# A change to a kernel

A Trainium2 kernel in Tile. Each change is traced through the code before it is run; then its result is given, and at the end why.

## The inputs

From the reference program:

~~~python
D_MODEL = 4096
BATCH = 1
SEQ = 256
DEPTH = 1
CHUNK = 64
Q_BLOCK = 128
MIX_WIDTH = D_MODEL
FOX_WIDTH = D_MODEL // 4
SSD_WIDTH = 3 * D_MODEL // 8
GDN_WIDTH = MIX_WIDTH - FOX_WIDTH - SSD_WIDTH
FOX_HEAD_DIM = 128
FOX_HEADS = FOX_WIDTH // FOX_HEAD_DIM
SSD_HEAD_DIM = 64
SSD_HEADS = SSD_WIDTH // SSD_HEAD_DIM
SSD_GROUPS = 4
SSD_HEADS_PER_GROUP = SSD_HEADS // SSD_GROUPS
SSD_STATE = 128
SSD_CONV_DIM = SSD_WIDTH + 2 * SSD_GROUPS * SSD_STATE
GDN_HEAD_DIM = 128
GDN_HEADS = GDN_WIDTH // GDN_HEAD_DIM
CONV_WIDTH = 4
EPS = 1e-6
IN_SIZES = (
    3 * FOX_WIDTH,
    FOX_HEADS,
    FOX_WIDTH,
    SSD_CONV_DIM,
    SSD_WIDTH,
    SSD_HEADS,
    3 * GDN_WIDTH,
    GDN_WIDTH,
    GDN_HEADS,
    GDN_HEADS,
)
IN_WIDTH = sum(IN_SIZES)
IN_SPLIT_POINTS = tuple(int(v) for v in np.cumsum(IN_SIZES)[:-1])
kernel_name = "hybrid_fox_ssd_gdn_parallel_heads"
_first_inputs = setup_inputs
_narrow_inputs = setup_inputs
~~~

The reference program's inputs, by name, type and shape:

~~~text
x: float32 [1, 256, 4096]
norm_w: float32 [1, 4096]
w_in: float32 [1, 4096, 14392]
w_out: float32 [1, 4096, 4096]
fox_b_f: float32 [1, 8]
fox_q_norm_w: float32 [1, 128]
fox_k_norm_w: float32 [1, 128]
fox_out_norm_w: float32 [1, 128]
ssd_conv_w: float32 [1, 4, 2560]
ssd_conv_b: float32 [1, 2560]
ssd_dt_bias: float32 [1, 24]
ssd_A_log: float32 [1, 24]
ssd_D: float32 [1, 24]
ssd_norm_w: float32 [1, 1536]
gdn_conv_w: float32 [1, 4, 4608]
gdn_dt_bias: float32 [1, 12]
gdn_A_log: float32 [1, 12]
gdn_norm_w: float32 [1, 128]
~~~

## The kernel

This version passes the check below.

~~~python
from contextlib import ExitStack
import numpy as np
import concourse.bass as bass
import concourse.tile as tile
from concourse import mybir
from concourse._compat import with_exitstack
F32 = mybir.dt.float32
F32R = mybir.dt.float32r
F16 = mybir.dt.float16
BF16 = mybir.dt.bfloat16
I32 = mybir.dt.int32
AF = mybir.ActivationFunctionType
ALU = mybir.AluOpType
AX = mybir.AxisListType
P = 128
D = 4096
T = 256
KT = 32
CK = 2
EPS = 1e-6
BIG = -1.0e30
HG = 4
FOX0, FOXF, FOXZ = 0, 3072, 3080
XS, BM, CM, SZ, SDT = 4104, 5640, 6152, 6664, 8200
GQ, GK, GV, GZ, GB, GA = 8224, 9760, 11296, 12832, 14368, 14380
NDT, NGA, NFF, NBE = 24, 12, 8, 12
NSP = NDT + NGA + NFF
NG = NSP + NBE
GATES = [(SDT, NDT), (GA, NGA), (FOXF, NFF), (GB, NBE)]
UNITS = []
for _g in range(3):
    for _n, _o in (("gq", GQ), ("gk", GK), ("gv", GV), ("gz", GZ)):
        UNITS.append((f"{_n}{_g}", _o + 512 * _g))
UNITS += [("sB", BM), ("sC", CM)]
UNITS += [(f"sx{_u}", XS + 512 * _u) for _u in range(3)]
UNITS += [(f"sz{_u}", SZ + 512 * _u) for _u in range(3)]
for _g in range(2):
    for _n, _o in (("fq", 0), ("fk", 1024), ("fv", 2048)):
        UNITS.append((f"{_n}{_g}", FOX0 + _o + 512 * _g))
UNITS += [(f"fz{_g}", FOXZ + 512 * _g) for _g in range(2)]
INW = NG + 512 * len(UNITS)
CUTS = [498] * 4 + [496] * 25
assert sum(CUTS) == INW == 14392
C_NW = 0
C_GCW = C_NW + KT
C_SCW = C_GCW + 36 * 4
C_SCB = C_SCW + 20 * 4
C_GN = C_SCB + 20
C_FQ = C_GN + 1
C_FK = C_FQ + 1
C_FO = C_FK + 1
C_SN = C_FO + 1
C_BIAS = C_SN + 12
C_ALOG = C_BIAS + NSP
C_SD = C_ALOG + NDT + NGA
NPRM = C_SD + NDT
M_ID, M_U, M_SL, M_SU = 0, 128, 256, 384
NCST = 512
LEVELS = (1, 2, 4, 8, 16, 32, 64)
def _consts():
    i = np.arange(P)
    ident = np.eye(P, dtype=np.float32)
    u = (i[:, None] <= i[None, :]).astype(np.float32)
    sl = (i[:, None] > i[None, :]).astype(np.float32)
    su = (i[:, None] < i[None, :]).astype(np.float32)
    cst = np.concatenate([ident, u, sl, su], axis=1)
    lev = np.zeros((P, len(LEVELS), P), np.float16)
    for n, b in enumerate(LEVELS):
        same = (i[:, None] // (2 * b)) == (i[None, :] // (2 * b))
        lev[:, n] = same & ((i[:, None] // b) % 2 == 0) & ((i[None, :] // b) % 2 == 1)
    return cst, lev
@with_exitstack
def tile_hybrid(ctx: ExitStack, tc: tile.TileContext, x, xT, w, wo, prm, cst, lev, out):
    nc = tc.nc
    cp = ctx.enter_context(tc.tile_pool(name="const", bufs=1))
    wp = ctx.enter_context(tc.tile_pool(name="wstream", bufs=3))
    hp = ctx.enter_context(tc.tile_pool(name="heads", bufs=1))
    sp = ctx.enter_context(tc.tile_pool(name="small", bufs=4))
    pp = ctx.enter_context(tc.tile_pool(name="psproj", bufs=3, space=bass.MemoryType.PSUM))
    ph = ctx.enter_context(tc.tile_pool(name="pshead", bufs=5, space=bass.MemoryType.PSUM))
    def r4(shape, dt=F32, name="r4"):
        return hp.tile(shape, dt, tag="r4", name=name, bufs=8)
    def t2(shape, dt=F32, name="t2"):
        return hp.tile(shape, dt, tag="t2", name=name, bufs=10)
    def h1(shape, name="h1"):
        return hp.tile(shape, F16, tag="h1", name=name, bufs=8)
    def small(n, name="sm", bufs=4):
        return sp.tile([P, n], F32, tag=f"{name}", name=name, bufs=bufs)
    def bank(name="bank"):
        return ph.tile([P, 512], F32, tag="bank", name=name)
    def v4(ap, n=4):
        return ap.rearrange("p (h c) -> p h c", h=n)
    def bc(ap, n):
        return ap.unsqueeze(2).broadcast_to([P, ap.shape[1], n])
    def mid(ap, n):
        return ap.unsqueeze(1).broadcast_to([P, n, ap.shape[1]])
    prm_s = cp.tile([P, NPRM], F32, name="prm_s")
    nc.scalar.dma_start(out=prm_s, in_=prm)
    cst_s = cp.tile([P, NCST], F32, name="cst_s")
    nc.scalar.dma_start(out=cst_s, in_=cst)
    lev_s = cp.tile([P, len(LEVELS), P], F16, name="lev_s")
    nc.scalar.dma_start(out=lev_s, in_=lev)
    ident = cst_s[:, M_ID:M_ID + P]
    U = cst_s[:, M_U:M_U + P]
    SL = cst_s[:, M_SL:M_SL + P]
    SU = cst_s[:, M_SU:M_SU + P]
    xh = [None] * KT
    xl = [None] * KT
    def load_x(j0):
        xr = r4([P, 4, T], name="xr")
        nc.scalar.dma_start(out=xr, in_=xT.rearrange("(p j) t -> p j t", p=P)[:, j0:j0 + 4, :])
        for jj in range(4):
            j = j0 + jj
            sc = prm_s[:, C_NW + j:C_NW + j + 1]
            h = cp.tile([P, T], F32R, tag=f"xh{j}", name=f"xh{j}")
            lo = cp.tile([P, T], F32R, tag=f"xl{j}", name=f"xl{j}")
            nc.scalar.activation(h, xr[:, jj, :], AF.Copy, scale=sc)
            nc.vector.scalar_tensor_tensor(out=lo, in0=xr[:, jj, :], scalar=sc, in1=h.bitcast(F32),
                                           op0=ALU.mult, op1=ALU.subtract)
            xh[j], xl[j] = h, lo
    def panel(src, n, before=None, lhs=None):
        ps = [pp.tile([P, 512], F32, tag="proj", name="proj") for _ in range(2)]
        for c in range(0, KT, CK):
            if before is not None:
                before(c)
            wr = wp.tile([P, CK, 512], F32, tag="wr", name="wr", bufs=3)
            nc.sync.dma_start(out=wr[:, :, :n], in_=src[:, c:c + CK, :])
            for j in range(CK):
                k = c + j
                wh = wp.tile([P, 512], F32R, tag="wh", name="wh")
                wl = wp.tile([P, 512], F32R, tag="wl", name="wl")
                nc.scalar.copy(wh[:, :n], wr[:, j, :n])
                nc.vector.tensor_tensor(out=wl[:, :n], in0=wr[:, j, :n], in1=wh[:, :n].bitcast(F32),
                                        op=ALU.subtract)
                a, b = (xh[k], xl[k]) if lhs is None else lhs(k)
                for tb in range(2):
                    ts = slice(tb * P, tb * P + P)
                    nc.tensor.matmul(ps[tb][:, :n], a[:, ts], wh[:, :n], start=k == 0, stop=False)
                    nc.tensor.matmul(ps[tb][:, :n], b[:, ts], wh[:, :n], start=False, stop=False)
                    nc.tensor.matmul(ps[tb][:, :n], a[:, ts], wl[:, :n], start=False, stop=k == KT - 1)
        return ps
    def rsqrt(v, n, name, bufs=2):
        y = small(n, f"{name}_y", bufs)
        t = small(n, f"{name}_t", bufs)
        nc.vector.tensor_scalar(out=t.bitcast(I32), in0=v.bitcast(I32), scalar1=1, scalar2=None,
                                op0=ALU.arith_shift_right)
        nc.vector.tensor_scalar(out=y.bitcast(I32), in0=t.bitcast(I32), scalar1=-1.0, scalar2=1597463007.0,
                                op0=ALU.mult, op1=ALU.add)
        for _ in range(3):
            nc.vector.tensor_tensor(out=t, in0=y, in1=y, op=ALU.mult)
            nc.vector.tensor_tensor(out=t, in0=t, in1=v, op=ALU.mult)
            nc.vector.tensor_scalar(out=t, in0=t, scalar1=-0.5, scalar2=1.5, op0=ALU.mult, op1=ALU.add)
            nc.vector.tensor_tensor(out=y, in0=y, in1=t, op=ALU.mult)
        return y
    def affine(dst, src, mul, add):
        nc.vector.tensor_scalar(out=dst, in0=src, scalar1=mul, scalar2=add, op0=ALU.mult, op1=ALU.add)
    st = {}
    def input_norm():
        part = cp.tile([P, 8], F32, name="part")
        for tb in range(2):
            for q in range(4):
                xt = r4([P, 1024], name="xt")
                nc.sync.dma_start(out=xt, in_=x[tb * P:tb * P + P, q * 1024:(q + 1) * 1024])
                sq = r4([P, 1024], name="xsq")
                nc.scalar.activation(sq, xt, AF.Square, accum_out=part[:, tb * 4 + q:tb * 4 + q + 1])
        ss = cp.tile([P, 2], F32, name="ss")
        nc.vector.tensor_reduce(out=ss, in_=v4(part, 2), op=ALU.add, axis=AX.X)
        affine(ss, ss, 1.0 / D, EPS)
        st["rstd"] = rsqrt(ss, 2, "xn", 1)
    def const_tiles():
        idb = cp.tile([P, P], BF16, name="idb")
        nc.vector.tensor_copy(idb, ident)
        idh = cp.tile([P, P], F16, name="idh")
        nc.vector.tensor_copy(idh, ident)
        mneg = cp.tile([P, P], BF16, name="mneg")
        nc.vector.tensor_scalar_mul(mneg, SL, BIG)
        slr = cp.tile([P, 2 * P], F32R, name="slr")
        nc.vector.tensor_scalar(out=slr[:, 0:P], in0=SL, scalar1=0.0, scalar2=1.0, op0=ALU.mult, op1=ALU.add)
        nc.vector.tensor_copy(slr[:, P:2 * P], SL)
        st.update(idb=idb, idh=idh, mneg=mneg, slr=slr)
    raw = {}
    def gates():
        gr = raw["gates"]
        pre = cp.tile([P, 2, NSP], F32, name="pre")
        nc.vector.tensor_tensor(out=pre, in0=gr[:, :, 0:NSP], in1=mid(prm_s[:, C_BIAS:C_BIAS + NSP], 2), op=ALU.add)
        f0 = NDT + NGA
        nc.vector.tensor_scalar_mul(pre[:, :, f0:NSP], pre[:, :, f0:NSP], -1.0)
        pf = pre.rearrange("p a b -> p (a b)")
        n = 2 * NSP
        ab = small(n, "g_ab", 1)
        nc.vector.scalar_tensor_tensor(out=ab, in0=pf, scalar=-1.0, in1=pf, op0=ALU.mult, op1=ALU.max)
        e = small(n, "g_e", 1)
        nc.scalar.activation(e, ab, AF.Exp, scale=-1.0)
        be = cp.tile([P, 2, NBE], F32, name="be")
        nc.scalar.activation(be, gr[:, :, NSP:NG], AF.Exp, scale=-1.0)
        ea = cp.tile([P, NSP], F32, name="ea")
        nc.vector.memset(ea[:, f0:NSP], -1.0)
        nc.scalar.activation(ea[:, 0:f0], prm_s[:, C_ALOG:C_ALOG + f0], AF.Exp)
        nc.vector.tensor_scalar_mul(ea[:, 0:f0], ea[:, 0:f0], -1.0)
        u = small(n, "g_u", 1)
        nc.vector.tensor_scalar_add(u, e, 1.0)
        res = small(n, "g_r", 1)
        nc.vector.scalar_tensor_tensor(out=res, in0=u, scalar=-1.0, in1=e, op0=ALU.add, op1=ALU.subtract)
        ru = small(n, "g_ru", 1)
        nc.vector.reciprocal(ru, u)
        nc.vector.tensor_tensor(out=res, in0=res, in1=ru, op=ALU.mult)
        lu = small(n, "g_lu", 1)
        nc.scalar.activation(lu, u, AF.Ln)
        nc.vector.tensor_tensor(out=lu, in0=lu, in1=res, op=ALU.subtract)
        spl = cp.tile([P, 2, NSP], F32, name="spl")
        nc.vector.scalar_tensor_tensor(out=spl.rearrange("p a b -> p (a b)"), in0=pf, scalar=0.0, in1=lu,
                                       op0=ALU.max, op1=ALU.add)
        ga = cp.tile([P, 2, NSP], F32, name="ga")
        nc.vector.tensor_tensor(out=ga, in0=spl, in1=mid(ea, 2), op=ALU.mult)
        gh = cp.tile([P, 2, NSP], F32R, name="gh")
        nc.vector.tensor_copy(gh, ga)
        gl = cp.tile([P, 2, NSP], F32R, name="gl")
        nc.vector.tensor_tensor(out=gl, in0=ga, in1=gh.bitcast(F32), op=ALU.subtract)
        nc.vector.tensor_scalar_add(be, be, 1.0)
        nc.vector.reciprocal(be, be)
        nbe = cp.tile([P, 2, NBE], F32, name="nbe")
        nc.vector.tensor_scalar_mul(nbe, be, -1.0)
        ps = bank("gps")
        nc.tensor.matmul(ps[:, 0:f0], U, ga[:, 1, 0:f0], start=True, stop=True)
        nc.tensor.matmul(ps[:, f0:2 * f0], SL, ga[:, 0, 0:f0], start=True, stop=True)
        dec = cp.tile([P, 2, f0], F32, name="dec")
        nc.scalar.activation(dec.rearrange("p a b -> p (a b)"), ps[:, 0:2 * f0], AF.Exp)
        st.update(spl=spl, ga=ga, gh=gh, gl=gl, be=be, nbe=nbe, gam=dec[:, 0, :], tail=dec[:, 1, :])
    def decay(tb, c0, n):
        g = [None, None]
        for i, src in enumerate((st["gh"], st["gl"])):
            g[i] = hp.tile([P, n, P], F32R, tag=f"G{i}", name=f"G{i}", bufs=1)
            nc.gpsimd.tensor_tensor(out=g[i], in0=mid(U, n), in1=bc(src[:, tb, c0:c0 + n].bitcast(F32), P),
                                    op=ALU.mult)
        ps = bank("dps")
        o = ps[:, 0:n * P]
        nc.tensor.matmul(o, st["slr"][:, P:2 * P], g[0].rearrange("p a b -> p (a b)"), start=True, stop=False)
        nc.tensor.matmul(o, st["slr"][:, P:2 * P], g[1].rearrange("p a b -> p (a b)"), start=False, stop=False)
        nc.tensor.matmul(o, st["idb"], mid(st["mneg"], n), start=False, stop=True)
        dt = t2([P, n, P], name="dmat")
        nc.scalar.activation(dt.rearrange("p a b -> p (a b)"), o, AF.Exp)
        return dt
    def conv_unit(src, cw, dst, bias=None):
        acc = r4([P, 4, T], name="acc")
        for pr in range(2):
            ps = bank("cps")
            for i in range(2):
                ct = 2 * pr + i
                for tb in range(2):
                    nc.tensor.transpose(ps[:, i * T + tb * P:i * T + tb * P + P],
                                        src[:, tb, ct * P:ct * P + P], ident)
            for i in range(2):
                ct = 2 * pr + i
                q = ps[:, i * T:(i + 1) * T]
                wc = [prm_s[:, cw + ct * 4 + j:cw + ct * 4 + j + 1] for j in range(4)]
                b = 0.0 if bias is None else prm_s[:, bias + ct:bias + ct + 1]
                nc.scalar.activation(acc[:, ct, :], q, AF.Identity, scale=wc[3], bias=b)
                for j in (2, 1, 0):
                    s = 3 - j
                    nc.vector.scalar_tensor_tensor(out=acc[:, ct, s:], in0=q[:, 0:T - s], scalar=wc[j],
                                                   in1=acc[:, ct, s:], op0=ALU.mult, op1=ALU.add)
        if dst is None:
            dst = acc
        nc.scalar.activation(dst, acc, AF.Silu)
        return dst
    def sumsq(dst, src):
        n, c = src.shape[1], src.shape[2]
        sq = t2([P, n, c], name="sq")
        nc.scalar.activation(sq, src, AF.Square)
        nc.vector.tensor_reduce(out=dst, in_=sq, op=ALU.add, axis=AX.X)
    mix = [None] * KT
    def to_mix(src, kt0, ncol, step=0):
        n = src[0].shape[1]
        for i0 in range(0, n, 2):
            m = min(2, n - i0)
            ps = bank("mps")
            for i in range(m):
                for tb in range(2):
                    nc.tensor.transpose(ps[:, i * T + tb * P:i * T + tb * P + P], src[tb][:, i0 + i, :], ident)
            for i in range(m):
                kt = kt0 + i0 + i
                if kt < 24:
                    mt = cp.tile([P, T], F32, name=f"mix{kt}")
                else:
                    if kt % 4 == 0:
                        st["fmix"] = hp.tile([P, 4, T], F32, tag="xtok", name=f"fmix{kt}", bufs=3)
                    mt = st["fmix"][:, kt % 4, :]
                c = ncol + step * (i0 + i)
                nc.scalar.activation(mt, ps[:, i * T:(i + 1) * T], AF.Copy, scale=prm_s[:, c:c + 1])
                mix[kt] = mt
    def gated_norm(ot, c, z):
        for tb in range(2):
            for h in range(HG):
                nc.vector.scalar_tensor_tensor(out=ot[tb][:, h, :], in0=ot[tb][:, h, :],
                                               scalar=c[:, tb * HG + h:tb * HG + h + 1],
                                               in1=z[:, tb, h * P:h * P + P], op0=ALU.mult, op1=ALU.mult)
    gd = {}
    def gdn_qkv(name, g):
        src = raw.pop(f"{name}{g}")
        cw = C_GCW + 4 * ({"gq": 0, "gk": 12, "gv": 24}[name] + 4 * g)
        if name == "gq":
            kq = [r4([P, HG, 2, P], name=f"kq{tb}") for tb in range(2)]
            acc = conv_unit(src, cw, None)
            for tb in range(2):
                nc.gpsimd.tensor_copy(kq[tb][:, :, 1, :], acc[:, :, tb * P:tb * P + P])
            ss = small(16, "ssqk", 2)
            for tb in range(2):
                ps = bank("qps")
                for h in range(HG):
                    nc.tensor.transpose(ps[:, h * P:h * P + P], kq[tb][:, h, 1, :], ident)
                sumsq(ss[:, 8 + 4 * tb:12 + 4 * tb], v4(ps))
            gd.update(kq=kq, ss=ss)
        elif name == "gk":
            kc = conv_unit(src, cw, None)
            ss = gd["ss"]
            kp = []
            for tb in range(2):
                ps = bank("kps")
                for h in range(HG):
                    nc.tensor.transpose(ps[:, h * P:h * P + P], kc[:, h, tb * P:tb * P + P], ident)
                sumsq(ss[:, 4 * tb:4 * tb + 4], v4(ps))
                kp.append(ps)
            nc.vector.tensor_scalar_add(ss, ss, EPS)
            rs = rsqrt(ss, 16, "rsqk")
            for tb in range(2):
                kn = t2([P, HG, P], name="kn")
                nc.vector.tensor_tensor(out=kn, in0=v4(kp[tb]), in1=bc(rs[:, 4 * tb:4 * tb + 4], P), op=ALU.mult)
                ps = bank("knps")
                for h in range(HG):
                    nc.tensor.transpose(ps[:, h * P:h * P + P], kn[:, h, :], ident)
                nc.scalar.copy(gd["kq"][tb][:, :, 0, :], v4(ps))
                if tb == 0:
                    kt = t2([P, HG, P], name="ktail")
                    c0 = NDT + HG * g
                    nc.gpsimd.tensor_tensor(out=kt, in0=kn, in1=bc(st["tail"][:, c0:c0 + HG], P), op=ALU.mult)
                    gd["ktail"] = kt
            gd["rs"] = rs
        else:
            vc = conv_unit(src, cw, None)
            vt = []
            for tb in range(2):
                ps = bank("vps")
                for h in range(HG):
                    nc.tensor.transpose(ps[:, h * P:h * P + P], vc[:, h, tb * P:tb * P + P], ident)
                v = t2([P, HG, P], name="vt")
                nc.scalar.copy(v, v4(ps))
                vt.append(v)
            gd["vt"] = vt
            gdn_core(g)
    def gdn_solve(tb, g):
        kq = gd["kq"][tb]
        dm = decay(tb, NDT + HG * g, HG)
        ds = t2([P, HG, P], name="ds")
        nc.gpsimd.tensor_tensor(out=ds, in0=dm, in1=mid(SU, HG), op=ALU.mult)
        qk = t2([P, HG, P], name="qk")
        m32 = t2([P, HG, P], name="m32")
        for pr in range(2):
            ps = bank("kkps")
            pv = ps.rearrange("p (h a c) -> p h a c", h=2, a=2)
            for i in range(2):
                h = 2 * pr + i
                nc.tensor.matmul(ps[:, i * T:(i + 1) * T], kq[:, h, 0, :], kq[:, h, :, :], start=True, stop=True)
            hs = slice(2 * pr, 2 * pr + 2)
            nc.vector.tensor_tensor(out=qk[:, hs, :], in0=pv[:, :, 1, :], in1=dm[:, hs, :], op=ALU.mult)
            for i in range(2):
                h = 2 * pr + i
                nc.vector.scalar_tensor_tensor(out=m32[:, h, :], in0=pv[:, i, 0, :],
                                               scalar=st["be"][:, tb, HG * g + h:HG * g + h + 1],
                                               in1=ds[:, h, :], op0=ALU.mult, op1=ALU.mult)
        m16 = h1([P, HG, P], name="m16")
        nc.scalar.copy(m16, m32)
        idh = st["idh"]
        tn = tt = None
        for n, b in enumerate(LEVELS):
            last = n == len(LEVELS) - 1
            mb = h1([P, HG, P], name="mb")
            nc.vector.tensor_tensor(out=mb, in0=m16, in1=mid(lev_s[:, n, :], HG), op=ALU.mult)
            if n == 0:
                ps = bank("aps")
                for h in range(HG):
                    nc.tensor.matmul(ps[:, h * P:h * P + P], mb[:, h, :], idh, start=True, stop=True)
                tn, tt = h1([P, HG, P], name="tn"), h1([P, HG, P], name="tt")
                nc.vector.tensor_tensor(out=tn, in0=mid(ident, HG), in1=v4(ps), op=ALU.subtract)
                nc.vector.tensor_tensor(out=tt, in0=mid(idh, HG), in1=mb, op=ALU.subtract)
                continue
            yp = bank("yps")
            for h in range(HG):
                nc.tensor.matmul(yp[:, h * P:h * P + P], mb[:, h, :], tn[:, h, :], start=True, stop=True)
            y = h1([P, HG, P], name="y")
            nc.scalar.copy(y, v4(yp))
            zp, zq = bank("zps"), bank("zqs")
            for h in range(HG):
                nc.tensor.matmul(zp[:, h * P:h * P + P], tt[:, h, :], y[:, h, :], start=True, stop=True)
                nc.tensor.matmul(zq[:, h * P:h * P + P], y[:, h, :], tt[:, h, :], start=True, stop=True)
            if last:
                tn2, tt2 = t2([P, HG, P], name="tn32"), t2([P, HG, P], name="tt32")
            else:
                tn2, tt2 = h1([P, HG, P], name="tn"), h1([P, HG, P], name="tt")
            nc.vector.tensor_tensor(out=tn2, in0=tn, in1=v4(zp), op=ALU.subtract)
            nc.vector.tensor_tensor(out=tt2, in0=tt, in1=v4(zq), op=ALU.subtract)
            tn, tt = tn2, tt2
        ap = bank("atps")
        for h in range(HG):
            nc.tensor.matmul(ap[:, h * P:h * P + P], m32[:, h, :], tn[:, h, :], start=True, stop=True)
        r = t2([P, HG, P], name="res")
        nc.gpsimd.tensor_tensor(out=r, in0=mid(ident, HG), in1=tn, op=ALU.subtract)
        nc.vector.tensor_tensor(out=r, in0=r, in1=v4(ap), op=ALU.subtract)
        r16 = h1([P, HG, P], name="r16")
        nc.scalar.copy(r16, r)
        cps = bank("cor")
        for h in range(HG):
            nc.tensor.matmul(cps[:, h * P:h * P + P], r[:, h, :], tt[:, h, :], start=True, stop=True)
        v16 = h1([P, HG, P], name="v16")
        nc.scalar.copy(v16, v4(cps))
        tf = t2([P, HG, P], name="tf")
        nc.vector.tensor_tensor(out=tf, in0=tt, in1=v4(cps), op=ALU.add)
        c2 = bank("cor2")
        for h in range(HG):
            nc.tensor.matmul(c2[:, h * P:h * P + P], r16[:, h, :], v16[:, h, :], start=True, stop=True)
        nc.vector.tensor_tensor(out=tf, in0=tf, in1=v4(c2), op=ALU.add)
        return qk, tf
    def mm4(name, lhs, rhs):
        ps = bank(name)
        for h in range(HG):
            nc.tensor.matmul(ps[:, h * P:h * P + P], lhs(h), rhs(h), start=True, stop=True)
        return ps
    def gdn_core(g):
        kq, vt, kt = gd["kq"], gd["vt"], gd["ktail"]
        hs = slice(HG * g, HG * g + HG)
        gam = st["gam"][:, NDT + HG * g:NDT + HG * g + HG]
        qk, tf = gdn_solve(0, g)
        ps = mm4("vn0", lambda h: tf[:, h, :], lambda h: vt[0][:, h, :])
        vn = t2([P, HG, P], name="vn")
        nc.vector.tensor_tensor(out=vn, in0=v4(ps), in1=bc(st["be"][:, 0, hs], P), op=ALU.mult)
        ps = mm4("s1", lambda h: kt[:, h, :], lambda h: vn[:, h, :])
        s1 = t2([P, HG, P], name="s1")
        nc.scalar.copy(s1, v4(ps))
        ps = mm4("o0", lambda h: qk[:, h, :], lambda h: vn[:, h, :])
        ot = [hp.tile([P, HG, P], F32, tag="ot", name=f"ot{tb}", bufs=2) for tb in range(2)]
        nc.scalar.copy(ot[0], v4(ps))
        qk, tf = gdn_solve(1, g)
        ps = mm4("ks", lambda h: kq[1][:, h, 0, :], lambda h: s1[:, h, :])
        nb = t2([P, HG, P], name="nb")
        for h in range(HG):
            nc.vector.scalar_tensor_tensor(out=nb[:, h, :], in0=ps[:, h * P:h * P + P], scalar=gam[:, h:h + 1],
                                           in1=vt[1][:, h, :], op0=ALU.mult, op1=ALU.subtract)
        ps = mm4("vn1", lambda h: tf[:, h, :], lambda h: nb[:, h, :])
        vn = t2([P, HG, P], name="vn")
        nc.vector.tensor_tensor(out=vn, in0=v4(ps), in1=bc(st["nbe"][:, 1, hs], P), op=ALU.mult)
        ps = mm4("qs", lambda h: kq[1][:, h, 1, :], lambda h: s1[:, h, :])
        qs = t2([P, HG, P], name="qs")
        nc.vector.tensor_tensor(out=qs, in0=v4(ps), in1=bc(gam, P), op=ALU.mult)
        ps = mm4("o1", lambda h: qk[:, h, :], lambda h: vn[:, h, :])
        nc.vector.tensor_tensor(out=ot[1], in0=qs, in1=v4(ps), op=ALU.add)
        so = small(8, "so", 2)
        for tb in range(2):
            sumsq(so[:, 4 * tb:4 * tb + 4], ot[tb])
        sq = small(8, "sqn", 2)
        nc.vector.tensor_scalar_mul(sq, gd["rs"][:, 8:16], float(P) ** -0.5)
        nc.vector.tensor_tensor(out=so, in0=so, in1=sq, op=ALU.mult)
        nc.vector.tensor_tensor(out=so, in0=so, in1=sq, op=ALU.mult)
        affine(so, so, 1.0 / P, EPS)
        c = rsqrt(so, 8, "rso")
        nc.vector.tensor_tensor(out=c, in0=c, in1=sq, op=ALU.mult)
        gd.update(ot=ot, c=c)
    def gdn_out(g):
        z = raw.pop(f"gz{g}")
        nc.scalar.activation(z, z, AF.Silu)
        gated_norm(gd["ot"], gd["c"], z)
        to_mix(gd["ot"], 4 * g, C_GN)
    sd = {}
    def ssd_bc(name):
        src = raw.pop(name)
        i = {"sB": 12, "sC": 16}[name]
        sd[name] = conv_unit(src, C_SCW + 4 * i, None, C_SCB + i)
        if name == "sB":
            ps = bank("btps")
            for g in range(4):
                nc.tensor.transpose(ps[:, g * P:g * P + P], sd["sB"][:, g, 0:P], ident)
            bt = t2([P, 4, P], name="btok")
            nc.scalar.copy(bt, v4(ps))
            sd["btok"] = bt
        else:
            cb = []
            for tb in range(2):
                ts = slice(tb * P, tb * P + P)
                ps = bank("cbps")
                for g in range(4):
                    nc.tensor.matmul(ps[:, g * P:g * P + P], sd["sB"][:, g, ts], sd["sC"][:, g, ts],
                                     start=True, stop=True)
                c = t2([P, 4, P], name="cb")
                nc.scalar.copy(c, v4(ps))
                cb.append(c)
            sd["cb"] = cb
            sd["xt"] = [hp.tile([P, 2, 512], F32, tag="xtok", name=f"xtok{u}", bufs=3) for u in range(3)]
    def ssd_x(u):
        src = raw.pop(f"sx{u}")
        xc = conv_unit(src, C_SCW + 16 * u, None, C_SCB + 4 * u)
        for tb in range(2):
            ps = bank("xtps")
            for i in range(4):
                nc.tensor.transpose(ps[:, i * P:i * P + P], xc[:, i, tb * P:tb * P + P], ident)
            nc.scalar.copy(sd["xt"][u][:, tb, :], ps)
        done = {0: (0,), 1: (1,), 2: (2, 3)}[u]
        for g in done:
            ssd_group(g)
    def pieces(g):
        a, o = 6 * g, 0
        while a < 6 * g + 6:
            n = min(6 * g + 6, (a // 8 + 1) * 8) - a
            yield a // 8, a % 8, n, o
            a, o = a + n, o + n
    def ssd_group(g):
        hh = slice(6 * g, 6 * g + 6)
        y_off = None
        for tb in range(2):
            xd = t2([P, 6, 64], name="xd")
            for u, a, n, o in pieces(g):
                xv = sd["xt"][u][:, tb, a * 64:(a + n) * 64].rearrange("p (h c) -> p h c", h=n)
                h0 = 6 * g + o
                nc.gpsimd.tensor_tensor(out=xd[:, o:o + n, :], in0=xv, in1=bc(st["spl"][:, tb, h0:h0 + n], 64),
                                        op=ALU.mult)
                nc.gpsimd.tensor_tensor(out=xv, in0=xv, in1=bc(prm_s[:, C_SD + h0:C_SD + h0 + n], 64), op=ALU.mult)
            m = [t2([P, 3, P], name="ms") for _ in range(2)]
            for i in range(2):
                dm = decay(tb, 6 * g + 3 * i, 3)
                nc.vector.tensor_tensor(out=m[i], in0=dm, in1=mid(sd["cb"][tb][:, g, :], 3), op=ALU.mult)
            yp = bank("yp")
            for h in range(6):
                nc.tensor.matmul(yp[:, h * 64:h * 64 + 64], m[h // 3][:, h % 3, :], xd[:, h, :], start=True, stop=True)
            yv = yp[:, 0:384].rearrange("p (h c) -> p h c", h=6)
            for u, a, n, o in pieces(g):
                xv = sd["xt"][u][:, tb, a * 64:(a + n) * 64].rearrange("p (h c) -> p h c", h=n)
                nc.vector.tensor_tensor(out=xv, in0=xv, in1=yv[:, o:o + n, :], op=ALU.add)
                if tb == 1:
                    nc.gpsimd.tensor_tensor(out=xv, in0=xv, in1=y_off[:, o:o + n, :], op=ALU.add)
            if tb == 0:
                nc.gpsimd.tensor_tensor(out=xd, in0=xd, in1=bc(st["tail"][:, hh], 64), op=ALU.mult)
                ps = bank("stps")
                nc.tensor.matmul(ps[:, 0:384], sd["btok"][:, g, :], xd.rearrange("p h c -> p (h c)"),
                                 start=True, stop=True)
                s = t2([P, 384], name="sst")
                nc.scalar.copy(s, ps[:, 0:384])
                ps = bank("yops")
                nc.tensor.matmul(ps[:, 0:384], sd["sC"][:, g, P:T], s, start=True, stop=True)
                y_off = t2([P, 6, 64], name="yoff")
                nc.vector.tensor_tensor(out=y_off, in0=ps[:, 0:384].rearrange("p (h c) -> p h c", h=6),
                                        in1=bc(st["gam"][:, hh], 64), op=ALU.mult)
    def ssd_z(u):
        z = raw.pop(f"sz{u}")
        nc.scalar.activation(z, z, AF.Silu)
        nc.gpsimd.tensor_tensor(out=sd["xt"][u], in0=sd["xt"][u], in1=z, op=ALU.mult)
        done = {0: (0,), 1: (1,), 2: (2, 3)}[u]
        for g in done:
            ssd_out(g)
    def ssd_out(g):
        ss = small(4, "ssy", 2)
        nc.vector.memset(ss, 0.0)
        for tb in range(2):
            for i, (u, a, n, o) in enumerate(pieces(g)):
                sq = t2([P, 384], name="ysq")
                nc.scalar.activation(sq[:, 0:n * 64], sd["xt"][u][:, tb, a * 64:(a + n) * 64], AF.Square,
                                     accum_out=ss[:, 2 * tb + i:2 * tb + i + 1])
        s2 = small(2, "ssy2", 2)
        nc.vector.tensor_reduce(out=s2, in_=v4(ss, 2), op=ALU.add, axis=AX.X)
        affine(s2, s2, 1.0 / 384, EPS)
        c = rsqrt(s2, 2, "rsy")
        yo = []
        for tb in range(2):
            y = t2([P, 3, P], name="yn")
            yf = y.rearrange("p a b -> p (a b)")
            for u, a, n, o in pieces(g):
                nc.vector.tensor_scalar_mul(yf[:, o * 64:(o + n) * 64], sd["xt"][u][:, tb, a * 64:(a + n) * 64],
                                            c[:, tb:tb + 1])
            yo.append(y)
        to_mix(yo, 12 + 3 * g, C_SN + 3 * g, 1)
    fx = {}
    def fox_qk(name, g):
        src = raw.pop(f"{name}{g}")
        sv = src.rearrange("p t (h c) -> p (t h) c", h=HG)
        sq = r4([P, 8, P], name="fsq")
        nc.scalar.activation(sq, sv, AF.Square)
        ss = small(8, "fss", 2)
        nc.vector.tensor_reduce(out=ss, in_=sq, op=ALU.add, axis=AX.X)
        affine(ss, ss, 1.0 / P, EPS)
        c = rsqrt(ss, 8, "frs")
        if name == "fq":
            nc.vector.tensor_scalar_mul(c, c, float(P) ** -0.5)
        nc.gpsimd.tensor_tensor(out=sv, in0=sv, in1=bc(c, P), op=ALU.mult)
        dst = r4([P, HG, T], name=f"{name}T")
        col = {"fq": C_FQ, "fk": C_FK}[name]
        for pr in range(2):
            ps = bank("fps")
            for i in range(2):
                h = 2 * pr + i
                for tb in range(2):
                    nc.tensor.transpose(ps[:, i * T + tb * P:i * T + tb * P + P], src[:, tb, h * P:h * P + P], ident)
            nc.scalar.activation(dst[:, 2 * pr:2 * pr + 2, :], v4(ps, 2), AF.Copy, scale=prm_s[:, col:col + 1])
        fx[name] = dst
    def fox_core(g):
        qT, kT, v = fx["fq"], fx["fk"], raw.pop(f"fv{g}")
        op = [bank("ofp") for _ in range(2)]
        slr, idb = st["slr"], st["idb"]
        for h in range(HG):
            col = NDT + NGA + HG * g + h
            gc = st["ga"]
            g0 = t2([P, P], name="g0")
            nc.gpsimd.tensor_tensor(out=g0, in0=U, in1=gc[:, 0, col:col + 1].broadcast_to([P, P]), op=ALU.mult)
            ga = t2([P, P], name="gall")
            nc.gpsimd.tensor_copy(ga, gc[:, 0, col:col + 1].broadcast_to([P, P]))
            g1 = []
            for i, src in enumerate((st["gh"], st["gl"])):
                t = hp.tile([P, P], F32R, tag=f"G{i}", name=f"fG{i}", bufs=1)
                nc.gpsimd.tensor_tensor(out=t, in0=U, in1=src[:, 1, col:col + 1].bitcast(F32).broadcast_to([P, P]),
                                        op=ALU.mult)
                g1.append(t)
            lp = bank("lgp")
            a = lp[:, 0:P]
            nc.tensor.matmul(a, qT[:, h, 0:P], kT[:, h, 0:P], start=True, stop=False)
            nc.tensor.matmul(a, g0, SL, start=False, stop=False)
            nc.tensor.matmul(a, st["mneg"], idb, start=False, stop=True)
            b = lp[:, P:3 * P]
            nc.tensor.matmul(b, qT[:, h, P:T], kT[:, h, :], start=True, stop=False)
            nc.tensor.matmul(b, g1[0], slr, start=False, stop=False)
            nc.tensor.matmul(b, g1[1], slr, start=False, stop=False)
            nc.tensor.matmul(lp[:, P:2 * P], ga, SL, start=False, stop=False)
            nc.tensor.matmul(lp[:, 2 * P:3 * P], st["mneg"], idb, start=False, stop=True)
            mx = small(2, "fmx", 2)
            nc.vector.reduce_max(out=mx[:, 0:1], in_=a, axis=AX.X)
            nc.vector.reduce_max(out=mx[:, 1:2], in_=b, axis=AX.X)
            nc.vector.tensor_scalar_mul(mx, mx, -1.0)
            pe = t2([P, 3 * P], name="pe")
            sm = small(2, "fsm", 2)
            nc.scalar.activation(pe[:, 0:P], a, AF.Exp, bias=mx[:, 0:1], accum_out=sm[:, 0:1])
            nc.scalar.activation(pe[:, P:3 * P], b, AF.Exp, bias=mx[:, 1:2], accum_out=sm[:, 1:2])
            nc.vector.reciprocal(sm, sm)
            nc.vector.tensor_scalar_mul(pe[:, 0:P], pe[:, 0:P], sm[:, 0:1])
            nc.vector.tensor_scalar_mul(pe[:, P:3 * P], pe[:, P:3 * P], sm[:, 1:2])
            tp = bank("ptp")
            for i in range(3):
                nc.tensor.transpose(tp[:, i * P:i * P + P], pe[:, i * P:i * P + P], ident)
            pt = t2([P, 3 * P], name="pt")
            nc.scalar.copy(pt, tp[:, 0:3 * P])
            cs = slice(h * P, h * P + P)
            nc.tensor.matmul(op[0][:, cs], pt[:, 0:P], v[:, 0, cs], start=True, stop=True)
            nc.tensor.matmul(op[1][:, cs], pt[:, P:2 * P], v[:, 0, cs], start=True, stop=False)
            nc.tensor.matmul(op[1][:, cs], pt[:, 2 * P:3 * P], v[:, 1, cs], start=False, stop=True)
        ot = [hp.tile([P, HG, P], F32, tag="ot", name=f"fot{tb}", bufs=2) for tb in range(2)]
        so = small(8, "so", 2)
        for tb in range(2):
            nc.scalar.copy(ot[tb], v4(op[tb]))
            sumsq(so[:, 4 * tb:4 * tb + 4], ot[tb])
        affine(so, so, 1.0 / P, EPS)
        fx[f"c{g}"] = rsqrt(so, 8, f"rfo{g}")
        fx[f"ot{g}"] = ot
    def fox_out(g):
        z = raw.pop(f"fz{g}")
        nc.scalar.activation(z, z, AF.Silu)
        gated_norm(fx[f"ot{g}"], fx[f"c{g}"], z)
        to_mix(fx[f"ot{g}"], 24 + 4 * g, C_FO)
    def unit_done(name):
        k, i = name[:2], name[2:]
        if name == "gates":
            gates()
        elif k in ("gq", "gk", "gv"):
            gdn_qkv(k, int(i))
        elif k == "gz":
            gdn_out(int(i))
        elif name in ("sB", "sC"):
            ssd_bc(name)
        elif k == "sx":
            ssd_x(int(i))
        elif k == "sz":
            ssd_z(int(i))
        elif k in ("fq", "fk"):
            fox_qk(k, int(i))
        elif k == "fv":
            fox_core(int(i))
        else:
            fox_out(int(i))
    spans, o = [("gates", 0, NG)], NG
    for name, _ in UNITS:
        spans.append((name, o, 512))
        o += 512
    def first(c):
        if c % 4 == 0:
            load_x(c)
    off = 0
    for i, n in enumerate(CUTS):
        src = w[off * D:(off + n) * D].rearrange("(p j n) -> p j n", p=P, n=n)
        ps = panel(src, n, first if i == 0 else None)
        if i == 0:
            const_tiles()
            input_norm()
        done = []
        for name, u0, uw in spans:
            lo, hi = max(u0, off), min(u0 + uw, off + n)
            if lo >= hi:
                continue
            if name not in raw:
                if name == "gates":
                    raw[name] = cp.tile([P, 2, NG], F32, name="graw")
                else:
                    raw[name] = r4([P, 2, 512], name=f"raw_{name}")
            for tb in range(2):
                nc.scalar.activation(raw[name][:, tb, lo - u0:hi - u0], ps[tb][:, lo - off:hi - off], AF.Copy,
                                     scale=st["rstd"][:, tb:tb + 1])
            if hi == u0 + uw:
                done.append(name)
        for name in done:
            unit_done(name)
        off += n
    ml = {}
    def mix_split(k):
        if k not in ml:
            h = cp.tile([P, T], F32R, tag=f"xh{k}", name=f"mh{k}")
            lo = cp.tile([P, T], F32R, tag=f"xl{k}", name=f"ml{k}")
            nc.scalar.copy(h, mix[k])
            nc.vector.tensor_tensor(out=lo, in0=mix[k], in1=h.bitcast(F32), op=ALU.subtract)
            ml[k] = (h, lo)
        return ml[k]
    for i in range(8):
        cs = slice(i * 512, (i + 1) * 512)
        ps = panel(wo[i].rearrange("p (j n) -> p j n", n=512), 512, lhs=mix_split)
        for tb in range(2):
            ts = slice(tb * P, tb * P + P)
            xr = t2([P, 512], name="xres")
            nc.scalar.dma_start(out=xr, in_=x[ts, cs])
            nc.vector.tensor_tensor(out=xr, in0=xr, in1=ps[tb], op=ALU.add)
            nc.scalar.dma_start(out=out[ts, cs], in_=xr)
def _layout(x, norm_w, w_in, w_out, fox_b_f, fox_q_norm_w, fox_k_norm_w, fox_out_norm_w, ssd_conv_w, ssd_conv_b,
            ssd_dt_bias, ssd_A_log, ssd_D, ssd_norm_w, gdn_conv_w, gdn_dt_bias, gdn_A_log, gdn_norm_w):
    a = lambda v: np.asarray(v)[0]
    x2 = a(x)
    w = a(w_in)
    cols = np.concatenate([np.arange(o, o + n) for o, n in GATES] + [np.arange(o, o + 512) for _, o in UNITS])
    parts, off = [], 0
    for n in CUTS:
        parts.append(np.take(w, cols[off:off + n], axis=1).reshape(-1))
        off += n
    wf = np.concatenate(parts)
    rows = np.concatenate([np.arange(2560, 4096), np.arange(1024, 2560), np.arange(0, 1024)])
    wo = a(w_out)[rows].reshape(KT, P, 8, 512).transpose(2, 1, 0, 3).reshape(8, P, KT * 512)
    col = lambda v, n: np.asarray(v).reshape(n, P).T
    row = lambda v: np.broadcast_to(np.asarray(v).reshape(1, -1), (P, np.asarray(v).size))
    taps = lambda v, n: np.asarray(v).reshape(4, n, P).transpose(2, 1, 0).reshape(P, 4 * n)
    prm = np.concatenate([
        a(norm_w).reshape(P, KT),
        taps(a(gdn_conv_w), 36),
        taps(a(ssd_conv_w), 20),
        col(a(ssd_conv_b), 20),
        col(a(gdn_norm_w), 1), col(a(fox_q_norm_w), 1), col(a(fox_k_norm_w), 1), col(a(fox_out_norm_w), 1),
        col(a(ssd_norm_w), 12),
        row(a(ssd_dt_bias)), row(a(gdn_dt_bias)), row(a(fox_b_f)),
        row(a(ssd_A_log)), row(a(gdn_A_log)),
        row(a(ssd_D)),
    ], axis=1)
    cst, lev = _consts()
    c = np.ascontiguousarray
    return {"x": c(x2), "xT": c(x2.T), "w": c(wf), "wo": c(wo), "prm": c(prm), "cst": c(cst), "lev": c(lev)}
def _trace(nc, arrays):
    args = {n: nc.dram_tensor(f"in_{n}", v.shape, mybir.dt.from_np(v.dtype), kind="ExternalInput").ap()
            for n, v in arrays.items()}
    args["out"] = nc.dram_tensor("out_0", (T, D), F32, kind="ExternalOutput").ap()
    with tile.TileContext(nc) as tc:
        tile_hybrid(tc, **args)
def kernel(**inputs):
    import concourse.bacc as bacc
    from concourse.bass_utils import run_bass_kernel_spmd
    arrays = _layout(**inputs)
    nc = bacc.Bacc("TRN2", target_bir_lowering=False, num_devices=1)
    _trace(nc, arrays)
    r = run_bass_kernel_spmd(nc, [{f"in_{n}": v for n, v in arrays.items()}], core_ids=[0])
    return r.results[0]["out_0"].reshape(1, T, D)
~~~

## The check

Each version is built for the chip and then run in the instruction-level simulator with its race detector on. The run must end, and the outputs must be finite and agree with the reference within bounds. A version can fail by a data race, a semaphore race, a deadlock, NaN or inf, wrong values, a read of memory that it has not written, or a refusal by the build. The simulator fills memory that was never written with NaN and refuses most reads of bytes that still belong to an earlier tile. Tile gives a tile its slot at its first write; tiles of one tag take their slots in the order in which the code first writes them, while other ready work may be reordered; a deadlock over slots is found when the kernel is built.

## Change 1, to the kernel above

~~~diff
--- before.py
+++ after.py
@@ -762,7 +762,7 @@
     args = {n: nc.dram_tensor(f"in_{n}", v.shape, mybir.dt.from_np(v.dtype), kind="ExternalInput").ap()
             for n, v in arrays.items()}
     args["out"] = nc.dram_tensor("out_0", (T, D), F32, kind="ExternalOutput").ap()
-    with tile.TileContext(nc) as tc:
+    with tile.TileContext(nc, linearize=True) as tc:
         tile_hybrid(tc, **args)
 def kernel(**inputs):
     import concourse.bacc as bacc
~~~

### Trace

1. The diff has one hunk. In `_trace`, `tile.TileContext(nc)` becomes `tile.TileContext(nc, linearize=True)`. No tile, shape, bank, tag, index or operand changes. What changes is the freedom of the scheduler: by its name the option holds instructions to the order in which the code traces them. The body of the option is not printed, so that meaning is taken from the name.

2. What follows for slots. A tile takes its slot at its first write, and an old tile of the same tag gives it up after its last access. In free scheduling, a first write that waits can be overtaken by other ready work. In code order it cannot. The question is therefore, for each tag, whether the tile that reuses a slot is first written before the old owner's last access in code order.

3. Streams. `proj` has 3 slots. A panel fills two, and both are read before the next panel begins: by the `AF.Copy` into `raw` in an input panel, by the `tensor_tensor` into `xr` in an output panel. `wr`, `wh` and `wl` are consumed within their own trip. `xh{j}`/`xl{j}` have one slot each; `mix_split` rewrites them only after the last of the 29 input panels. These tags close.

4. `r4`, 8 slots. At `gk0` the live tiles are raw gk0, the started raw gv0, `kq0`, `kq1` and `kc`, five in all. At `fk` they are raw, the next raw, `fsq`, `fqT` and `fkT`, also five. During ssd they are src, next raw, `sC` and `xc`, with `sB` as well until `cb`. The count never passes 8.

5. `t2`, 10 slots. The peak in `gdn_solve(0)` is `vt` twice, `ktail`, `qk`, `m32`, `tn32`, `tt32`, `res` and `tf`, nine in all; `dmat` and `ds` are finished after `m32`. `h1`, 8 slots: `m16`, `mb`, `tn`, `tt`, `y` and the new pair make seven. `bank`, 5 slots: in `gdn_qkv` for gk, two `kp` and one `knps`; in `fox_core`, two `op`, `lgp` and `ptp`. `G0`/`G1` with one slot each are read by their matmuls before the next `decay` or head. All close in code order.

6. `xtok`, 3 slots: `xtok0..2` have their last reads in `ssd_out(3)`, before `fmix24` and `fmix28` are written. This tag closes as well.

7. `ot`, 2 slots, in the GDN part. `gdn_core(g)` writes `ot[0]` and `ot[1]`, and `gdn_out(g)` follows at `gz{g}`, before `gv{g+1}`, because UNITS lists gq, gk, gv, gz for each group. Group by group the pair is finished before the next. Does the fox part keep that pattern?

8. It does not. UNITS appends `fq, fk, fv` for g=0, then for g=1, and only afterwards `UNITS += [(f"fz{_g}", ...) for _g in range(2)]`. The code order is `fox_core(0)`, `fox_core(1)`, `fox_out(0)`, `fox_out(1)`. `fox_core(0)` fills both slots with `fot0`, `fot1` and keeps them as `fx["ot0"]`. Their last accesses are `gated_norm(fx["ot0"], ...)` and the transposes in `to_mix`, both in `fox_out(0)`.

9. Positions by column: fv1 ends and fz0 starts at 56 + 26·512 = 13368, inside the cut [12904, 13400). So `unit_done("fv1")` runs with only 32 columns of `raw["fz0"]` copied. fz0 ends at 13880, in the next cut [13400, 13896), after another panel. At `nc.scalar.copy(ot[0], v4(op[0]))` of g=1 both `ot` slots still belong to group 0.

10. Can the unlinearized version live with this? Yes: fz0's panel, its copy into `raw`, `Silu`, `gated_norm` and `to_mix` need nothing from group 1's `ot`. Group 1's core holds two `op` banks, leaving three for `mps`, whose first writes come after the core's banks in any case. The scheduler can run `fox_out(0)` ahead of the blocked copy.

11. With code order enforced, group 1's copy needs the release of group 0's `fot0`, the release needs `fox_out(0)`, and `fox_out(0)` must come after that copy. That is a cycle with no third slot to break it, and it depends on no timing.

12. Other failures: ordering only adds edges, so races and stale reads become less likely, and no operand or space changes. The forecast is that the build finds the deadlock over tag `ot` while scheduling, before anything is simulated. The remaining doubt is the unseen meaning of the option.

Verdict before the run: it deadlocks (chance of passing: 6 in 100).

### Result

The version deadlocked.

~~~text
DeadlockException: Deadlock detected!
Tile fot0_13258 (needed by I-13261, InstTensorCopy from kernel.py::651) is waiting for a slot of tag 'ot' of pool 'heads' (bufs=2); all of that tag's slots are held by fot0_11932, fot1_11933.
If the tiles on a line above must be live at the same time, raise bufs= for their tag or give some of them another tag.
  line 772, in kernel: _trace(nc, arrays)
  line 765, in _trace: with tile.TileContext(nc, linearize=True) as tc:
~~~

## Trying a fix

Steps 8 to 11 found it. The waiting `fot0_13258` is group 1's, needed by copy I-13261; holders `fot0_11932` and `fot1_11933` are group 0's, filling tag `ot` (bufs=2) until `fox_out(0)`. The repair must place `fz0` before `fv1`, as GDN's unit order does.

~~~diff
--- before.py
+++ after.py
@@ -38,5 +38,5 @@
     for _n, _o in (("fq", 0), ("fk", 1024), ("fv", 2048)):
         UNITS.append((f"{_n}{_g}", FOX0 + _o + 512 * _g))
-UNITS += [(f"fz{_g}", FOXZ + 512 * _g) for _g in range(2)]
+    UNITS.append((f"fz{_g}", FOXZ + 512 * _g))
 INW = NG + 512 * len(UNITS)
 CUTS = [498] * 4 + [496] * 25
~~~

Code order becomes `fox_core(0)`, `fox_out(0)`, `fox_core(1)`, `fox_out(1)`, so both `ot` slots are free at group 1's copy. `_layout` and `spans` both read UNITS, hence columns stay matched, and 28 units still total 14392. No memory is added. `fmix24` is written earlier but after `ssd_out(3)`; `r4` stays under 8. The remaining risk is a later fault under `linearize=True`, in the output panels, that the deadlock hid. Chance of passing: 91 in 100.

The patched version passed the check.

The run confirms that `fox_out(0)` before `fox_core(1)` ends the deadlock under `linearize=True`; the patched version was not run on a chip. The patch cures the fault and gives up only the old column order. "The repair must place" is too strong: a separate tag for one fox group's pair would break the cycle too, if there is space for its two slots. "28 units still total 14392" is false: they hold 14336 columns, and the 56 gate columns make 14392.

## Why change 1 failed

The deciding rule, a slot given at first write, comes from the check's description. The enforced order is read from the option's name and agrees with the message. Before the change, other ready work could be reordered: `fox_out(0)` needs nothing of group 1's `ot`, so it could run ahead and free the pair.

On a chip. The build stops while the instructions are being ordered, so no program exists and nothing reaches a chip.

The trace in hindsight. The forecast of the deadlock was right, by the true cause; steps 8, 9 and 11 decided it.

False steps:
- Step 4: "also five" at `fk`. `fsq` ends at its `tensor_reduce`, before `fkT` is first written; the peak there is 4.
- Step 5: "nine in all" for `t2`. `m32` and `tn32` are released before `tf`; the peak in `gdn_solve(0)` is 7, and the tag's is 8, in `ssd_group` at `tb == 1`.
- Step 5: "make seven" for `h1`. `mb` and `y` end before the new pair; the peak is 4.
- Step 5: "two `kp` and one `knps`" and "two `op`, `lgp` and `ptp`". `kp[0]` ends before `knps`, and `lgp` before `ptp`: 2 and 3.
- Step 6: "`xtok0..2` have their last reads in `ssd_out(3)`". `xtok0` ends in `ssd_out(1)`, `xtok1` in `ssd_out(2)`.

- Step 11: "no third slot to break it". The cycle is real, but a third slot alone would not break it: `fox_core(1)` writes two `ot` tiles before `fox_out(0)`, so with code order enforced the old unit order needs four slots.

The slips of steps 4 to 6 all overstate a count or a lifetime, so those tags still close, as the pass of the patched version bears out.

To carry over. When a change fixes the issue order of a Tile kernel, walk each tag in code order and check that no tile is first written, with all its slots held, before the last access of the tile it must replace. Look hardest at results kept in a dictionary for a unit that comes after the next group's producer.
